# A change to a kernel

A Trainium2 kernel in Tile. Each change is traced through the code before it is run; then its result is given, and at the end why.

## The inputs

From the reference program:

~~~python
D_MODEL = 1024
BATCH = 1
SEQ = 512
DEPTH = 1
N_HEADS = 8
QK_NOPE_DIM = 64
QK_ROPE_DIM = 32
V_HEAD_DIM = 64
Q_LORA_RANK = 256
KV_LORA_RANK = 128
ATTN_WIDTH = N_HEADS * V_HEAD_DIM
CONV_WIDTH = 512
CONV_K = 3
N_BRANCH = 2
BRANCH_WIDTH = 512
D_FF = 2816
N_SUB = 3
ROPE_THETA = 10000.0
Q_BLOCK = 128
EPS = 1e-6
IN_COLS = Q_LORA_RANK + KV_LORA_RANK + QK_ROPE_DIM + 3 * CONV_WIDTH + N_BRANCH * D_MODEL
kernel_name = "hybrid_mla_shortconv_macaron_adaln"
_drawn_inputs = setup_inputs
def setup_inputs(seed: int = 0) -> dict:
    key = jax.random.key(seed)
    ks = jax.random.split(key, 20)
    f32 = jnp.float32
    def nrm(k, shape, fan_in):
        return jax.random.normal(k, shape, f32) * (fan_in ** -0.5)
    def gain(k, shape):
        return 1.0 + 0.02 * jax.random.normal(k, shape, f32)
    x = jax.random.normal(ks[0], (BATCH, SEQ, D_MODEL), f32)
    c = jax.random.normal(ks[1], (BATCH, D_MODEL), f32)
    offsets = jax.random.randint(ks[2], (BATCH, 1), 0, 1024, dtype=jnp.int32)
    positions = jnp.arange(SEQ, dtype=jnp.int32)[None, :] + offsets
    return {
        "x": x,
        "c": c,
        "positions": positions,
        "w_ada": nrm(ks[3], (DEPTH, D_MODEL, 3 * N_SUB * D_MODEL), D_MODEL),
        "b_ada": 0.01 * jax.random.normal(ks[4], (DEPTH, 3 * N_SUB * D_MODEL), f32),
        "norm_w": gain(ks[5], (DEPTH, N_SUB, D_MODEL)),
        "ffn_w13": nrm(ks[6], (DEPTH, 2, D_MODEL, 2 * D_FF), D_MODEL),
        "ffn_w2": nrm(ks[7], (DEPTH, 2, D_FF, D_MODEL), D_FF),
        "w_in": nrm(ks[8], (DEPTH, D_MODEL, IN_COLS), D_MODEL),
        "q_a_norm": gain(ks[9], (DEPTH, Q_LORA_RANK)),
        "w_uq": nrm(ks[10], (DEPTH, Q_LORA_RANK, N_HEADS * (QK_NOPE_DIM + QK_ROPE_DIM)), Q_LORA_RANK),
        "kv_a_norm": gain(ks[11], (DEPTH, KV_LORA_RANK)),
        "w_ukv": nrm(ks[12], (DEPTH, KV_LORA_RANK, N_HEADS * (QK_NOPE_DIM + V_HEAD_DIM)), KV_LORA_RANK),
        "q_norm_nope": gain(ks[13], (DEPTH, QK_NOPE_DIM)),
        "k_norm_nope": gain(ks[14], (DEPTH, QK_NOPE_DIM)),
        "q_norm_rope": gain(ks[15], (DEPTH, QK_ROPE_DIM)),
        "k_norm_rope": gain(ks[16], (DEPTH, QK_ROPE_DIM)),
        "conv_w": nrm(ks[17], (DEPTH, CONV_K, CONV_WIDTH), CONV_K),
        "w_branch": nrm(ks[18], (DEPTH, N_BRANCH, BRANCH_WIDTH, D_MODEL), BRANCH_WIDTH),
        "w_out": nrm(ks[19], (DEPTH, D_MODEL, D_MODEL), D_MODEL),
    }
def setup_inputs(seed=0):
    import zlib
    import numpy as np
    out = dict(_drawn_inputs(seed))
    spreads = {}
    factors = {'b_ada': 2.989,
     'q_a_norm': 8.0,
     'kv_a_norm': 8.0,
     'q_norm_nope': 8.0,
     'k_norm_nope': 8.0,
     'q_norm_rope': 8.0,
     'k_norm_rope': 8.0}
    for name, (base, spread) in spreads.items():
        noise = np.random.default_rng([zlib.crc32(name.encode()), seed]).standard_normal(out[name].shape)
        drawn = base * np.exp(spread * noise) if base else spread * noise
        out[name] = __import__('jax').numpy.asarray(drawn.astype(out[name].dtype))
    for name, factor in factors.items():
        out[name] = (out[name] * factor).astype(out[name].dtype)
    return out
~~~

## The kernel

This version passes the check below. Parts that the changes do not touch are left out, as marked.

~~~python
from contextlib import ExitStack
import concourse.bass as bass
import concourse.tile as tile
from concourse import mybir
from concourse._compat import with_exitstack
from concourse.masks import make_identity
F32 = mybir.dt.float32
F32R = mybir.dt.float32r
BF16 = mybir.dt.bfloat16
I32 = mybir.dt.int32
AF = mybir.ActivationFunctionType
ALU = mybir.AluOpType
AX = mybir.AxisListType
P = 128
T = 512
D = 1024
KD = D // P
NB = T // P
FF = 2816
NF = FF // P
# ... lines 21 to 24 left out
DV = 64
RQ = 256
RKV = 128
CW = 512
CPROJ = RQ + RKV + DR
# ... lines 30 to 37 stand in the diff
@with_exitstack
def tile_hybrid_block(ctx, tc, xT, pack0, pack1, pos, ada01, ada, w13f0, w13f1, w13a, w13b, w2, w_c, w_cg, w_uq, w_ukv,
                      w_br, w_out, out):
    nc = tc.nc
# ... lines 42 to 48 stand in the diff
        return psum.tile([P, T], F32, tag="mm", name=name, bufs=3)
# ... lines 50 to 67 stand in the diff
        raw = raw_load(src, n, name)
# ... lines 69 to 83 stand in the diff
    x_in = [block(f"x_in{g}") for g in range(2)]
    x = [x_in[k // 4][:, (k % 4) * T : (k % 4 + 1) * T] for k in range(KD)]
    w01 = [block(f"ada01_{j}") for j in range(2)]
    for k in range(KD):
        nc.sync.dma_start(out=x[k], in_=xT[k])
# ... lines 89 to 93 left out
    ones_c = const.tile([P, 2], F32, name="ones_c")
    nc.vector.memset(ones_c, 1.0)
# ... lines 96 to 110 left out
    def mod_col(v, j, n=1):
        return mod[:, 8 * v + j : 8 * v + j + n]
    def ada_finish(v, j, n, ps):
        s, which = divmod(v, 3)
        b = bada_sb[:, 8 * v + j : 8 * v + j + n]
        m = mod_col(v, j, n)
        nc.vector.tensor_tensor(out=m, in0=ps, in1=b, op=ALU.add)
        if which == 1:
            nc.vector.scalar_tensor_tensor(out=m, in0=m, scalar=1.0, in1=nw_sb[:, 8 * s + j : 8 * s + j + n],
                                           op0=ALU.add, op1=ALU.mult)
        elif which == 2:
            nc.vector.tensor_scalar(out=m, in0=m, scalar1=0.5, scalar2=None, op0=ALU.mult)
    def scale_add(acc, src, k, first):
        c = c_act[:, k : k + 1]
        if first:
            nc.vector.tensor_scalar(out=acc, in0=src, scalar1=c, scalar2=None, op0=ALU.mult)
        else:
            nc.vector.scalar_tensor_tensor(out=acc, in0=src, scalar=c, in1=acc, op0=ALU.mult, op1=ALU.add)
    def ada_first(j):
        if j == len(w01):
            w01.append(block(f"ada01_{j}"))
            nc.sync.dma_start(out=w01[j], in_=ada01[j])
# ... lines 133 to 145 stand in the diff
            if j and i == 0:
                for a in range(n):
                    nc.scalar.activation(out=t[:, a], in_=w[:, ks.start + a, 0, :], func=AF.Copy,
                                         scale=c_act[:, ks.start + a : ks.start + a + 1])
            else:
                nc.gpsimd.tensor_tensor(out=t[:, :n], in0=w[:, ks, 0, :], op=ALU.mult,
                                        in1=c_act[:, ks].unsqueeze(2).to_broadcast([P, n, P]))
        if j:
            nc.gpsimd.tensor_tensor(out=pr[0], in0=pr[0], in1=pr[1], op=ALU.add)
        for n in (2, 1)[: 2 if j else 1]:
            nc.gpsimd.tensor_tensor(out=pr[0][:, :n], in0=pr[0][:, :n], in1=pr[0][:, n : 2 * n], op=ALU.add)
        sums = [[(pr[0][:, i, :], ones_c[:, 0:1]) for i in range(n)], []]
        for i, (v, ks) in enumerate(chains):
            if ks:
                sums[v].append((acc[:, i * P : (i + 1) * P], ones_c[:, 0:1]))
        left = [range(n0, KD - np_), range(nd, KD)]
        for v in (1, 0):
            ops = [(w[:, k, v, :], c_act[:, k : k + 1]) for k in left[v]] + sums[v]
            for i, (lhs, col) in enumerate(ops):
                nc.tensor.matmul(ps[:, v : v + 1], lhs, col, start=i == 0, stop=i == len(ops) - 1)
# ... lines 166 to 180 stand in the diff
            return
        cs = tmp.tile([P, KD], F32, tag="ada_c", name=f"ada_c{v}")
        for i in range(2):
            pt = aux(f"ps_ada{v}_{i}")
            for j in range(4):
                nc.tensor.transpose(pt[:, j * P : (j + 1) * P], ada_acc[v][i][:, j * P : (j + 1) * P], ident)
            nc.vector.tensor_reduce(out=cs[:, 4 * i : 4 * i + 4], in_=pt.rearrange("p (j t) -> p j t", t=P), op=ALU.add, axis=AX.X)
        ada_finish(v, 0, KD, cs)
    ada_todo = [(v, k) for v in range(2, 9) for k in range(KD)]
# ... lines 190 to 205 stand in the diff
                a = self.acc[:, c0 : c0 + n]
                nc.vector.tensor_tensor(out=a, in0=a, in1=sq[:, c0 : c0 + n], op=ALU.add)
        def rstd(self, b0, nb):
# ... lines 209 to 218 stand in the diff
            nc.gpsimd.tensor_tensor(out=self.r[:, :nb], in0=v[:, :nb], in1=mhalf[:, :nb], op=ALU.pow)
        def spread(self, b0, nb):
            s = f"{self.sub}_{b0}"
            dg = slot(f"dg{s}")
            d3 = dg[:, : nb * P].rearrange("p (b t) -> p b t", t=P)
            nc.vector.tensor_tensor(out=d3, in0=ident.unsqueeze(1).to_broadcast([P, nb, P]),
                                    in1=self.r[:, :nb].unsqueeze(2).to_broadcast([P, nb, P]), op=ALU.mult)
            rb = aux(f"rb{s}")
            nc.tensor.matmul(rb[:, : nb * P], ones_m, dg[:, : nb * P], start=True, stop=True)
# ... lines 228 to 240 stand in the diff
            rb = self.spread(b0, nb)
            for k in range(KD):
                self.chunk(k, rb, b0 * P, nb * P)
                yield
# ... lines 245 to 255 stand in the diff
            nc.vector.scalar_tensor_tensor(out=o, in0=ps, scalar=mod_col(self.v, m), in1=self.xin[m][:, c0 : c0 + n],
                                           op0=ALU.mult, op1=ALU.add)
            nc.sync.dma_start(out=self.dst[m][:, c0 : c0 + n], in_=o)
    def stream(units):
        w = [units[0][0]()]
        yield
        for i, (_, emit) in enumerate(units):
            if i + 1 < len(units):
                w.append(units[i + 1][0]())
            yield from emit(w[i])
    def whole(name, src, n, rhs, done):
        def emit(w):
            ps = mm(f"p_{name}")
            for k in range(n):
                mm3(ps, w(k), rhs[k], k == 0, k == n - 1)
# ... lines 271 to 276 stand in the diff
        n_last = len(pace) // len(groups)
        jobs = [(m, 0, T) for m in range(KD - n_last)]
        jobs += [(m, c0, c0 + T // 2) for c0 in (0, T // 2) for m in range(KD - n_last, KD)]
        pace = iter(pace)
        kept = {}
        def unit(m, c0, c1, u):
            c, n = groups[u]
            def emit(w):
                if u == 0:
                    res.ps = mm(f"{name}_{m}_{c0}")
                if c0 and norm is not None:
                    for _ in range(next(pace)):
                        next(norm.steps, None)
                for k in range(n):
                    mm3(res.ps[:, c0:c1], w(k), cols(rhs[c + k], c0, c1 - c0), c + k == 0, c + k == len(rhs) - 1)
                yield
                if u < len(groups) - 1:
                    return
                res.put(m, res.ps[:, c0:c1], c0, c1 - c0)
                if norm is not None:
                    norm.add(m, c0, c1 - c0)
                    if m == KD - 1:
                        drain(norm.steps)
                        norm.steps = norm.prepare(c0 // P, (c1 - c0) // P)
            def load():
                if c0 == u == 0:
                    res.fetch(m)
                w = src(m)[:, c * P : (c + n) * P]
                if not keep or m < KD - n_last:
                    return weights(w, n * P, f"{name}{m}_{c0}_{u}")
                if c0 == 0:
                    b = block(f"{name}{m}", F32R)
                    kept[m] = b[:, : n * P], b[:, n * P : 2 * n * P]
                    split_to(*kept[m], raw_load(w, n * P, f"{name}{m}"))
                return lambda i: cols(kept[m], i * P, P)
            return (load, emit)
        return [unit(*j, u) for j in jobs for u in range(len(groups))]
# ... lines 314 to 331 stand in the diff
        nt = 2 * first
        wf = []
        wb = []
        def first_weights(k):
            n = T * 4 // (nt * P)
            if k % n == 0:
# ... lines 338 to 378 stand in the diff
        rope_tmp = block("rope_tmp")
        def rope_tile(i):
            return rope_tmp[:, 64 * i : 64 * i + 64].rearrange("p (b f) -> p b f", f=16)
        posf = rope_tmp[:, 448 : 448 + NB]
        nc.vector.tensor_copy(out=posf, in_=pos_i)
        ang = rope_tile(0)
        for b in range(NB):
            nc.vector.tensor_scalar(out=ang[:, b, :], in0=invf, scalar1=posf[:, b : b + 1], scalar2=None, op0=ALU.mult)
# ... lines 387 to 391 left out
        for name, quarter in (("sin", 0.0), ("cos", 0.25)):
            kk = rope_tile(1 + 3 * len(trig))
            nc.vector.tensor_scalar(out=kk, in0=ang, scalar1=1.0 / TWO_PI, scalar2=quarter, op0=ALU.mult, op1=ALU.add)
            nc.vector.tensor_scalar(out=kk, in0=kk, scalar1=MAGIC, scalar2=None, op0=ALU.add)
            nc.vector.tensor_scalar(out=kk, in0=kk, scalar1=MAGIC, scalar2=None, op0=ALU.subtract)
            r = rope_tile(2 + 3 * len(trig))
            nc.vector.scalar_tensor_tensor(out=r, in0=kk, scalar=-C1, in1=ang, op0=ALU.mult, op1=ALU.add)
            nc.vector.scalar_tensor_tensor(out=r, in0=kk, scalar=-C2, in1=r, op0=ALU.mult, op1=ALU.add)
            nc.vector.scalar_tensor_tensor(out=r, in0=kk, scalar=-C3, in1=r, op0=ALU.mult, op1=ALU.add)
            if quarter:
                nc.vector.tensor_scalar(out=r, in0=r, scalar1=TWO_PI / 4, scalar2=None, op0=ALU.add)
# ... lines 403 to 406 left out
        for nm, w in (("q", wqr_sb), ("k", wkr_sb)):
            for fn in ("cos", "sin"):
                tb = const.tile([P, NB, DR], F32, name=f"rt_{nm}{fn}")
                for j in range(2):
# ... lines 411 to 417 stand in the diff
    ada_first(0)
    rb0 = n0.spread(0, NB)
    def first_chunk(c0, k):
        if k + 1 < KD:
            ada_first(k + 1)
        n0.chunk(k, rb0)
# ... lines 424 to 431 stand in the diff
        hl = block(f"wc{u}", F32R)
        hl = hl[:, : 2 * CPROJ], hl[:, 2 * CPROJ : 4 * CPROJ]
        split_to(*hl, raw[:, : 2 * CPROJ])
        wc += [cols(hl, i * CPROJ, CPROJ) for i in range(2)]
# ... lines 436 to 439 left out
    def room():
        for t in wuq:
            yield t[:, 2 * 768 : 2 * 768 + 3 * P]
        t = block("cT", F32R)
        for i in range(5):
            yield cols((t,), i * 3 * P, 3 * P)[0]
        yield slot("cTl3", F32R)[:, : 3 * P]
    wuq = block("wuqh", F32R), block("wuql", F32R)
    cT_room = room()
    lat = {}
    def latent_products(b):
        ps = lat[b] = aux(f"pc{b}")
# ... lines 452 to 456 left out
        for i, (lo, hi) in enumerate(((0, RQ), (RQ, RQ + RKV), (RQ + RKV, CPROJ))):
# ... lines 458 to 462 left out
        for i, (lo, hi) in enumerate(((0, RQ), (RQ, RQ + RKV))):
# ... lines 464 to 467 left out
    def latent_transposed(b):
# ... lines 469 to 472 left out
        hl = tuple(next(cT_room) for z in "hl")
# ... lines 474 to 477 left out
    def qkv_weights():
        for k in range(2):
            raw = raw_load(w_uq[k], 768, f"wuq{k}")
# ... lines 481 to 487 left out
    def qkv_products(b):
# ... lines 489 to 499 left out
        for i, ps, n, d in ((1, pkn, 512, DN), (0, pqn, 512, DN), (2, pqr, 256, DR)):
            sq = slot(f"sqq{b}_{i}")
# ... lines 502 to 507 left out
    def qkv_transposed(b):
# ... lines 509 to 518 left out
        for nm, src, dst, nh in (("q", qr, q_s, H), ("k", kr_raw[:, b : b + 1, :], k_s, 1)):
# ... lines 520 to 531 left out
        for g in range(2):
            for nm, src, w in (("k", k_s, wk96), ("q", q_s, wq96)):
# ... lines 534 to 536 left out
                if nm == "k":
                    hi, lo = cols(kT[g], b * T, T)
                else:
                    hi, lo = (qb_[:, (2 * g + z) * T : (2 * g + z + 1) * T] for z in range(2))
# ... lines 541 to 544 left out
    class Bank:
        def __init__(self, b, g, h0, nh):
            self.b, self.g, self.h0, self.nh, self.n, self.s = b, g, h0, nh, (b + 1) * P, f"{b}_{g}_{h0}"
        def softmax(self):
# ... lines 549 to 564 left out
            for i in range(nh):
                nc.scalar.activation(out=p_sb[:, i * n : (i + 1) * n], in_=ps[:, i * n : (i + 1) * n], func=AF.Exp,
                                     bias=nmax[:, i : i + 1], accum_out=sm[:, i : i + 1])
# ... lines 568 to 573 left out
        def transpose(self):
            pt = aux(f"pt{self.s}")
            m = self.nh * self.n
            for j in range(m // P):
                nc.tensor.transpose(pt[:, j * P : (j + 1) * P], self.p_sb[:, j * P : (j + 1) * P], ident)
            self.pT = tuple(slot(f"pT{z}{self.s}", F32R) for z in "hl")
            split_to(*cols(self.pT, 0, m), pt[:, :m])
# ... lines 581 to 596 left out
    def gate(g, m, rhs, done):
# ... lines 598 to 608 left out
    def conv(j):
        t = []
        def copy(ps):
            t.append(slot2(f"xv_sb{j}"))
            nc.scalar.copy(out=t[0], in_=ps)
# ... lines 614 to 629 left out
    def in_halves(x_part, g_part):
        (name_x, src_x, done_x), (name_g, src_g, done_g) = x_part, g_part
        w, ps = [None, None], [None, None]
        def part(i, c0, c1):
            for k in range(KD):
                mm3(ps[i][:, c0:c1], w[i](k), cols(n1.h[k], c0, c1 - c0), k == 0, k == KD - 1)
                if k % 4 == 3:
                    if c0 and k == KD - 1:
                        (done_x, done_g)[i](ps[i])
                    if c0 or k == KD - 1:
                        yield
        def emit_x(wx):
            w[0], ps[0] = wx, mm(f"p_{name_x}")
            yield from part(0, 0, T // 2)
        def emit_g(wg):
            w[1], ps[1] = wg, mm(f"p_{name_g}")
            yield from part(1, 0, T // 2)
            yield from part(0, T // 2, T)
            yield from part(1, T // 2, T)
        return [(lambda: weights(src_x, WMAX, name_x), emit_x), (lambda: weights(src_g, WMAX, name_g), emit_g)]
    conv_parts = [part for j in range(4) for part in conv(j)]
    under = stream(in_halves(*conv_parts[:2]) + [whole(name, src, KD, n1.h, done) for name, src, done in conv_parts[2:]]
                   + [u for m in range(KD) for u in gate(1, m, oc, keep)])
    def fill(n):
# ... lines 654 to 660 stand in the diff
    drain(second)
    next(under)
    next(under)
    qkv_weights()
    latent_transposed(0)
    drain(latent_products(2))
    latent_transposed(1)
    qkv_products(0)
    drain(latent_products(3))
# ... lines 670 to 674 left out
    for b in range(NB):
        qkv_transposed(b)
        nh = (4, 2, 1, 1)[b]
        for i, (g, h0) in enumerate((g, h0) for g in range(2) for h0 in range(0, 4, nh)):
            bank = Bank(b, g, h0, nh)
# ... lines 680 to 693 left out
    oa_b = block("oah", F32R), block("oal", F32R)
    oas = [cols(oa_b, j * T, T) for j in range(4)]
    for j in range(4):
        oa = slot(f"oa{j}")
        nc.sync.dma_start(out=oa, in_=oad[j])
        split_to(*oas[j], oa)
    mg = [None] * KD
    def merge(m, y):
        yc = slot2(f"yc{m}")
        nc.sync.dma_start(out=yc, in_=ycd[m])
        nc.vector.tensor_tensor(out=y, in0=y, in1=yc, op=ALU.add)
        if m % 2 == 0:
            mb.append(block(f"mg{m}", F32R))
        z = (m % 2) * 2 * T
        mg[m] = mb[-1][:, z : z + T], mb[-1][:, z + T : z + 2 * T]
# ... lines 709 to 723 stand in the diff
    def a(name):
        return np.asarray(i[name])
    def cols(v, n):
        return v.reshape(n, P).T
    def kmajor(w, n):
        k = w.shape[0] // P
        return w.reshape(k, P, n, P).transpose(2, 1, 0, 3).reshape(n, P, k * P)
    w_in = a("w_in")[0]
    c0 = CPROJ
    conv_in, gates = w_in[:, c0 : c0 + 3 * CW], w_in[:, c0 + 3 * CW :]
    uq = a("w_uq")[0].reshape(2, P, H, DH)
    ukv = a("w_ukv")[0].reshape(P, H, DN + DV)
    w13 = a("ffn_w13")[0].reshape(2, KD, P, 2, NF, P)
# ... lines 737 to 743 stand in the diff
        return np.concatenate([v, np.ones(P - DN, v.dtype)])[:, None]
    inv_freq = np.float32(1.0) / (np.float32(10000.0) ** (np.arange(0, DR, 2, dtype=np.float32) / np.float32(DR)))
    w_ada = a("w_ada")[0].reshape(KD, P, 9, D)
    d = {
        "xT": a("x")[0].T.reshape(KD, P, T),
        "pack0": np.concatenate([cols(a("c")[0], KD), cols(a("b_ada")[0], 72), cols(a("norm_w")[0].reshape(-1), 24)], axis=1),
        "pack1": np.concatenate([rows(a("q_a_norm")[0]), rows(a("kv_a_norm")[0]),
                                 a("conv_w")[0].T.reshape(4, P, 3).transpose(1, 0, 2).reshape(P, 12),
                                 rows(a("q_norm_rope")[0]), rows(a("k_norm_rope")[0]), rows(inv_freq),
                                 head(a("q_norm_nope")[0]), head(a("k_norm_nope")[0])], axis=1),
        "pos": cols(a("positions")[0], NB),
        "ada01": w_ada[:, :, :2].reshape(KD, P, 2, KD, P).transpose(3, 1, 0, 2, 4).reshape(KD, P, 2 * D),
        "ada": w_ada[:, :, 2:].reshape(4, 2, P, 7, D).transpose(3, 0, 2, 1, 4),
        "w13f0": pairs(0, 0, FIRST[0]),
        "w13f1": pairs(1, 0, FIRST[1]),
        "w13a": tiles(0, FIRST[0]),
        "w13b": tiles(1, FIRST[1]),
        "w2": np.stack([kmajor(a("ffn_w2")[0, j], KD) for j in range(2)]),
        "w_c": w_in[:, :c0].reshape(4, 2, P, c0).transpose(0, 2, 1, 3).reshape(4, P, 2 * c0),
# ... lines 763 to 769 left out
def kernel(**inputs):
# ... lines 771 to 777 left out
    for name, a in _layouts(inputs).items():
        arrays[f"in_{name}_dram"] = a
        args.append(nc.dram_tensor(f"in_{name}_dram", a.shape, _mybir.dt.from_np(a.dtype), kind="ExternalInput").ap())
    args.append(nc.dram_tensor("out_0_dram", _OUT, _mybir.dt.float32, kind="ExternalOutput").ap())
# ... lines 782 to 786 left out
~~~

## The check

Each version is built for the chip and then run in the instruction-level simulator with its race detector on. The run must end, and the outputs must be finite and agree with the reference within bounds. A version can fail by a data race, a semaphore race, a deadlock, NaN or inf, wrong values, a read of memory that it has not written, or a refusal by the build. The simulator fills memory that was never written with NaN and refuses most reads of bytes that still belong to an earlier tile. Tile gives a tile its slot at its first write; tiles of one tag take their slots in the order in which the code first writes them, while other ready work may be reordered; a deadlock over slots is found when the kernel is built. The race detector takes semaphore waits and drains, with what follows from them, as order. Queue order serves between TensorE's matmuls and transposes, except in the row-tile case below; on another engine it does not order a compute instruction's write after an earlier compute instruction's read, whatever the distance. It also counts as data races, when nothing orders them, two engines on one PSUM bank and 32-partition quadrant, reads included; two matmuls from different row tiles of one tiling mode into one bank and quadrant; and two Pool instructions in which different Q7 cores both read or both write the same 16 partitions, the cores being counted from each operand's start partition. A wait on an engine's compute instruction covers its earlier compute instructions. Most reads of SBUF or PSUM bytes last written under another tensor's name are refused, padding included.

## Change 1, to the kernel above

~~~diff
--- before.py
+++ after.py
@@ -30,8 +30,15 @@
 EPS = 1e-6
 SCALE = float(DH) ** -0.5
 WMAX = 1024
+NBLOCK = 17
+BUFS = {"ffn": {"slot": 5, "wide": 10, "sum": 4}, "mixer": {"slot": 11, "slot2": 4, "wr": 4, "wh": 4, "wl": 4}}
 WSUB = 512
-FIRST = (3, 2)
+FIRST = (2, 2)
+HALF = T // 2
+PHASES = (((0, 6), (6, 14), (14, 22)), ((0, 8), (8, 16), (16, 22)))
+PRODUCTS = (("Z3", "T3", 1, 0), ("G1", "B11", 0, 0), ("U2", "T4", 1, 1), ("Z1", "t1", 0, 1),
+            ("Z2", "T2", 1, 0), ("G2", "B21", 0, 0), ("Z4", "B22", 0, 1))
+OPERANDS = {"B11": (0, 0), "B12": (0, 1), "B21": (0, 2), "B22": (0, 3), "t1": (1, 0), "T3": (1, 1), "T2": (1, 2), "T4": (1, 3)}
 PACK0 = (0, 8, 80, 104)
 PACK1 = (0, RQ + RKV, 396, 428, 460, 476, 477, 478)
 FILL = (4, (1, 1, 1, 0), (2, 1, 1, 1), (3, 2, 3, 3))
@@ -42,7 +49,6 @@
     const = ctx.enter_context(tc.tile_pool(name="const", bufs=1))
     act = ctx.enter_context(tc.tile_pool(name="act", bufs=1))
     tmp = ctx.enter_context(tc.tile_pool(name="tmp", bufs=2))
-    wp = ctx.enter_context(tc.tile_pool(name="wp", bufs=1))
     psum = ctx.enter_context(tc.tile_pool(name="psum", bufs=1, space=bass.MemoryType.PSUM))
     dram = ctx.enter_context(tc.tile_pool(name="dram", bufs=1, space=bass.MemoryType.DRAM))
     def mm(name):
@@ -50,18 +56,33 @@
     def aux(name):
         return psum.tile([P, T], F32, tag="aux", name=name, bufs=5)
     def block(name, dt=F32):
-        return act.tile([P, 4 * T], dt, tag="block", name=name, bufs=13)
+        return act.tile([P, 4 * T], dt, tag="block", name=name, bufs=NBLOCK)
+    section = {}
+    def enter(kind):
+        if section:
+            section["ctx"].close()
+        section["ctx"] = ctx.enter_context(ExitStack())
+        section["kind"] = kind
+        section["pool"] = section["ctx"].enter_context(tc.tile_pool(name=kind + str(section.setdefault("n", 0)), bufs=1, reuse_waits="tile"))
+        section["n"] += 1
+    def short(tag, n, name, dt=F32):
+        return section["pool"].tile([P, n], dt, tag=tag, name=name, bufs=BUFS[section["kind"]][tag])
     def slot(name, dt=F32):
-        return act.tile([P, T], dt, tag="slot", name=name, bufs=11)
+        return short("slot", T, name, dt)
     def slot2(name, dt=F32):
-        return act.tile([P, T], dt, tag="slot2", name=name, bufs=4)
+        return short("slot2", T, name, dt)
+    def wide(name, dt=F32):
+        return short("wide", WMAX, name, dt)
+    enter("ffn")
+    def halved(t):
+        return t[:, :T], t[:, T:]
     def cols(pair, c0, n):
         return tuple(t[:, c0 : c0 + n] for t in pair)
     def split_to(hi, lo, src):
         nc.scalar.copy(out=hi, in_=src)
         nc.vector.tensor_tensor(out=lo, in0=src, in1=hi.bitcast(F32), op=ALU.subtract)
     def raw_load(src, n, name):
-        raw = wp.tile([P, WMAX], F32, tag="wr", name=f"wr_{name}", bufs=4)
+        raw = wide(f"wr_{name}") if section["kind"] == "ffn" else short("wr", WMAX, f"wr_{name}")
         nc.sync.dma_start(out=raw[:, :n], in_=src)
         return raw
     def weights(src, n, name):
@@ -69,15 +90,15 @@
         parts = []
         for c0 in range(0, n, WSUB):
             m = min(WSUB, n - c0)
-            hi = wp.tile([P, WSUB], F32R, tag="wh", name=f"wh_{name}_{c0}", bufs=4)
-            lo = wp.tile([P, WSUB], F32R, tag="wl", name=f"wl_{name}_{c0}", bufs=4)
+            hi = short("wh", WSUB, f"wh_{name}_{c0}", F32R)
+            lo = short("wl", WSUB, f"wl_{name}_{c0}", F32R)
             split_to(hi[:, :m], lo[:, :m], raw[:, c0 : c0 + m])
             parts.append((hi, lo))
         return lambda i: cols(parts[i * P // WSUB], i * P % WSUB, P)
-    def mm3(ps, a, b, first, last):
-        nc.tensor.matmul(ps, a[0], b[0], start=first, stop=False)
-        nc.tensor.matmul(ps, a[0], b[1], start=False, stop=False)
-        nc.tensor.matmul(ps, a[1], b[0], start=False, stop=last)
+    def mm3(ps, a, b, first, last, parts=False):
+        nc.tensor.matmul(ps, a[0], b[0], start=first, stop=False, skip_group_check=parts)
+        nc.tensor.matmul(ps, a[0], b[1], start=False, stop=False, skip_group_check=parts)
+        nc.tensor.matmul(ps, a[1], b[0], start=False, stop=last, skip_group_check=parts)
     pk0 = const.tile([P, PACK0[-1]], F32, name="pk0")
     nc.sync.dma_start(out=pk0, in_=pack0)
     c_sb, bada_sb, nw_sb = (pk0[:, i:j] for i, j in zip(PACK0, PACK0[1:]))
@@ -133,13 +154,14 @@
         w = w01[j].rearrange("p (k v c) -> p k v c", v=2, c=P)
         ps = aux(f"ps01_{j}")
         nd, n0, np_ = (6, 3, 4) if j == 0 else (7, 0, 8)
-        acc = slot2(f"acc01_{j}")
+        acc = wide(f"acc01_{j}")
         chains = [(1, range(0, nd, 2)), (1, range(1, nd, 2)), (0, range(n0))]
         for n in range(4):
             for i, (v, ks) in enumerate(chains):
                 if n < len(ks):
                     scale_add(acc[:, i * P : (i + 1) * P], w[:, ks[n], v, :], ks[n], n == 0)
-        pr = [slot(f"pr01_{j}_{i}").rearrange("p (k c) -> p k c", c=P) for i in range((np_ + 3) // 4)]
+        prs = wide(f"pr01_{j}")
+        pr = [prs[:, i * T : (i + 1) * T].rearrange("p (k c) -> p k c", c=P) for i in range((np_ + 3) // 4)]
         for i, t in enumerate(pr):
             ks = slice(KD - np_ + 4 * i, min(KD, KD - np_ + 4 * i + 4))
             n = ks.stop - ks.start
@@ -166,15 +188,14 @@
         for v in (1, 0):
             ada_finish(v, j, 1, ps[:, v : v + 1])
     ada_acc = {}
-    ada_raw = [None]
     def ada_unit(v, k):
-        if k % 2 == 0:
-            raw = block(f"ada_{v}_{k}")
-            nc.sync.dma_start(out=raw.rearrange("p (u c) -> p u c", u=2), in_=ada[v - 2, k // 2])
-            ada_raw[0] = raw
-        raw = ada_raw[0][:, k % 2 * D : (k % 2 + 1) * D]
+        raw = raw_load(ada[v - 2, k // 2][:, k % 2], D, f"ada_{v}_{k}")
         if k == 0:
-            ada_acc[v] = [slot(f"ada_acc{v}_{i}") for i in range(2)]
+            if section["kind"] == "ffn":
+                both = wide(f"ada_acc{v}")
+                ada_acc[v] = [both[:, i * T : (i + 1) * T] for i in range(2)]
+            else:
+                ada_acc[v] = [slot(f"ada_acc{v}_{i}") for i in range(2)]
         for i in range(2):
             scale_add(ada_acc[v][i], raw[:, i * T : (i + 1) * T], k, k == 0)
         if k < KD - 1:
@@ -190,16 +211,20 @@
     def ada_step(n):
         for _ in range(min(n, len(ada_todo))):
             ada_unit(*ada_todo.pop(0))
+    def chunks(tiles):
+        return [tiles[k // 4][:, (k % 4) * T : (k % 4 + 1) * T] for k in range(KD)]
     class Norm:
-        def __init__(self, sub, x):
-            self.sub, self.x, self.acc, self.last, self.steps = sub, x, None, {}, iter(())
-            self.h = []
+        def __init__(self, sub, tiles):
+            self.sub, self.acc, self.steps = sub, None, iter(())
+            self.tiles = tiles
+            self.h, self.pairs, self.tsums = [], [], []
+        @property
+        def x(self):
+            return chunks(self.tiles)
         def add(self, k, c0=0, n=T):
             sq = slot(f"sq{self.sub}_{k}_{c0}")
             nc.scalar.activation(out=sq[:, c0 : c0 + n], in_=self.x[k][:, c0 : c0 + n], func=AF.Square)
-            if k == KD - 1 and self.sub:
-                self.last[c0] = sq
-            elif k == 0:
+            if k == 0:
                 self.acc = act.tile([P, T], F32, tag="nacc", name=f"nacc{self.sub}", bufs=1)
                 nc.vector.tensor_copy(out=self.acc, in_=sq)
             else:
@@ -209,10 +234,8 @@
             s = f"{self.sub}_{b0}"
             ps = aux(f"ps_ss{s}")
             for b in range(nb):
-                parts = [self.acc] + [self.last[c] for c in (b0 * P,) if c in self.last]
-                for i, t in enumerate(parts):
-                    nc.tensor.matmul(ps[:, b : b + 1], t[:, (b0 + b) * P : (b0 + b + 1) * P], ones_c[:, 0:1],
-                                     start=i == 0, stop=i == len(parts) - 1)
+                nc.tensor.matmul(ps[:, b : b + 1], self.acc[:, (b0 + b) * P : (b0 + b + 1) * P], ones_c[:, 0:1],
+                                 start=True, stop=True)
             v = tmp.tile([P, NB], F32, tag="nv", name=f"nv{s}")
             nc.vector.tensor_scalar(out=v[:, :nb], in0=ps[:, :nb], scalar1=1.0 / D, scalar2=EPS, op0=ALU.mult, op1=ALU.add)
             self.r = tmp.tile([P, NB], F32, tag="nr", name=f"nr{s}")
@@ -228,13 +251,40 @@
             return rb
         def chunk(self, k, rb, c0=0, n=T):
             if len(self.h) == k:
-                self.h.append(tuple(act.tile([P, T], F32R, tag=f"h{z}{k}", name=f"h{z}{self.sub}_{k}") for z in "hl"))
+                if k % 2 == 0:
+                    self.pairs.append(block(f"h{self.sub}_{k}", F32R))
+                b, o = self.pairs[-1], k % 2 * T
+                self.h.append((b[:, o : o + T], b[:, 2 * T + o : 3 * T + o]))
             hi, lo = cols(self.h[k], c0, n)
             g, sh = mod_col(3 * self.sub + 1, k), mod_col(3 * self.sub, k)
-            t = slot(f"ht{self.sub}_{k}_{c0}")[:, :n]
-            nc.vector.scalar_tensor_tensor(out=t, in0=self.x[k][:, c0 : c0 + n], scalar=g, in1=rb[:, :n], op0=ALU.mult, op1=ALU.mult)
-            nc.scalar.activation(out=hi, in_=t, func=AF.Identity, bias=sh)
-            nc.vector.scalar_tensor_tensor(out=lo, in0=t, scalar=sh, in1=hi.bitcast(F32), op0=ALU.add, op1=ALU.subtract)
+            x = self.x[k][:, c0 : c0 + n]
+            if self.sub == 1:
+                t = slot(f"ht{self.sub}_{k}_{c0}")[:, :n]
+                nc.vector.scalar_tensor_tensor(out=t, in0=x, scalar=g, in1=rb[:, :n], op0=ALU.mult, op1=ALU.mult)
+                nc.scalar.activation(out=hi, in_=t, func=AF.Identity, bias=sh)
+                nc.vector.scalar_tensor_tensor(out=lo, in0=t, scalar=sh, in1=hi.bitcast(F32), op0=ALU.add, op1=ALU.subtract)
+                return
+            nc.vector.scalar_tensor_tensor(out=x, in0=x, scalar=g, in1=rb[:, :n], op0=ALU.mult, op1=ALU.mult)
+            nc.scalar.activation(out=hi, in_=x, func=AF.Identity, bias=sh)
+            nc.scalar.activation(out=x, in_=x, func=AF.Identity, bias=sh)
+            nc.vector.tensor_tensor(out=lo, in0=x, in1=hi.bitcast(F32), op=ALU.subtract)
+        def sums(self, i):
+            h = self.raw(i)
+            q = h.rearrange("p (q n) -> p q n", n=HALF)
+            t = wide(f"T{self.sub}_{i}")
+            t4 = t.rearrange("p (q n) -> p q n", n=HALF)
+            nc.vector.tensor_tensor(out=t4[:, 0:2], in0=q[:, 0:2], in1=q[:, 1:4:2], op=ALU.subtract)
+            nc.vector.tensor_tensor(out=t4[:, 2], in0=t4[:, 0], in1=q[:, 3], op=ALU.add)
+            nc.vector.tensor_tensor(out=t4[:, 3], in0=q[:, 2], in1=t4[:, 2], op=ALU.subtract)
+            b = block(f"T{self.sub}_{i}", F32R)
+            split_to(b[:, :WMAX], b[:, WMAX:], t)
+            self.tsums.append(b)
+        def raw(self, i):
+            return self.tiles[i // 2][:, i % 2 * WMAX : (i % 2 + 1) * WMAX]
+        def operand(self, name, i):
+            which, q = OPERANDS[name]
+            b = (self.pairs, self.tsums)[which][i]
+            return tuple(b[:, z * WMAX + q * HALF : z * WMAX + (q + 1) * HALF] for z in range(2))
         def prepare(self, b0, nb):
             self.rstd(b0, nb)
             yield
@@ -245,11 +295,15 @@
     class Residual:
         def __init__(self, i, prev, v_gate, dst):
             self.i, self.prev, self.v, self.dst = i, prev, v_gate, dst
-            self.tiles = [block(f"x{i}_{g}") for g in range(2)]
-            self.x = [self.tiles[k // 4][:, (k % 4) * T : (k % 4 + 1) * T] for k in range(KD)]
-            self.xin = {}
+            self.xin, self.part, self.tiles = {}, {}, [None, None]
+        def room(self):
+            self.tiles[:] = [block(f"x{self.i}_{g}") for g in range(2)]
+            self.x = chunks(self.tiles)
         def fetch(self, m):
-            self.xin[m] = slot2(f"xin{self.i}_{m}")
+            if section["kind"] == "ffn":
+                self.xin[m], self.part[m] = halved(wide(f"xin{self.i}_{m}"))
+            else:
+                self.xin[m] = slot2(f"xin{self.i}_{m}")
             nc.sync.dma_start(out=self.xin[m], in_=self.prev[m])
         def put(self, m, ps, c0=0, n=T):
             o = self.x[m][:, c0 : c0 + n]
@@ -271,6 +325,7 @@
                 if k % 4 == 3:
                     if k == n - 1:
                         done(ps)
+                        ada_step(1)
                     yield
         return (lambda: weights(src, n * P, name), emit)
     def out_rows(name, src, groups, rhs, res, norm, pace, keep=False):
@@ -314,18 +369,39 @@
     def drain(steps):
         for _ in steps:
             pass
-    def ffn(i, norm, spans, chunk, ada_per_pair, res, next_norm, pace):
-        a_pieces = [None] * NF
+    def run(jobs):
+        w = {}
+        drain(jobs[0][0](w))
+        for i, (_, body) in enumerate(jobs):
+            after = {}
+            steps = jobs[i + 1][0](after) if i + 1 < len(jobs) else iter(())
+            for _ in body(w):
+                next(steps, None)
+            drain(steps)
+            w = after
+    def split_wide(w, src, names, name):
+        n = src.shape[1]
+        if n <= T:
+            hl = wide(f"{name}_hl", F32R)
+            hi, lo = hl[:, :n], hl[:, T : T + n]
+        else:
+            hi, lo = wide(f"{name}_h", F32R)[:, :n], wide(f"{name}_l", F32R)[:, :n]
+        split_to(hi, lo, src)
+        m = n // len(names)
+        for i, q in enumerate(names):
+            w[q] = cols((hi, lo), i * m, m)
+    def ffn(i, norm, spans, chunk, res, next_norm, pace):
+        a_pieces = {}
         ab = []
-        def evac(f, pg, pu):
+        yd = [dram.tile([KD, P, T], F32, name=f"yd{i}_{z}") for z in range(2)]
+        def evac(f, gate, up):
             if f % 2 == 0:
                 ab.append(block(f"a{i}_{f}", F32R))
             o = (f % 2) * 2 * T
             hl = ab[-1][:, o : o + T], ab[-1][:, o + T : o + 2 * T]
-            sg = slot(f"sg{i}_{f}")
-            nc.scalar.activation(out=sg, in_=pg, func=AF.Silu)
             av = slot(f"av{i}_{f}")
-            nc.vector.tensor_tensor(out=av, in0=sg, in1=pu, op=ALU.mult)
+            nc.scalar.activation(out=av, in_=gate, func=AF.Silu)
+            nc.vector.tensor_tensor(out=av, in0=av, in1=up, op=ALU.mult)
             split_to(*hl, av)
             a_pieces[f] = hl
         first = FIRST[i]
@@ -338,41 +414,140 @@
                 wb.append((block(f"wfh{i}_{k}", F32R), block(f"wfl{i}_{k}", F32R)))
             wf.append(cols(wb[-1], (k % n) * nt * P, nt * P))
             raw = raw_load((w13f0, w13f1)[i][k], nt * P, f"wf{i}_{k}")[:, : nt * P]
-            hi, lo = wf[k]
-            nc.scalar.copy(out=hi, in_=raw)
-            n = nt * P if i or k == 0 else 4 * P
-            nc.vector.tensor_tensor(out=lo[:, :n], in0=raw[:, :n], in1=hi[:, :n].bitcast(F32), op=ALU.subtract)
-            if n < nt * P:
-                nc.gpsimd.tensor_tensor(out=lo[:, n:], in0=raw[:, n:], in1=hi[:, n:].bitcast(F32), op=ALU.subtract)
-        units = []
-        pair = {}
-        for f in range(first, NF):
-            def gate_done(ps, f=f):
-                pair[f] = ps
-            def up_done(ps, f=f):
-                evac(f, pair[f], ps)
-                ada_step(ada_per_pair)
-            units.append(whole(f"g{i}_{f}", (w13a, w13b)[i][f - first, 0], KD, norm.h, gate_done))
-            units.append(whole(f"u{i}_{f}", (w13a, w13b)[i][f - first, 1], KD, norm.h, up_done))
-        units += out_rows(f"w2{i}", lambda m: w2[i, m], [(0, 8), (8, 8), (16, 6)], a_pieces, res, next_norm, pace)
-        rest = stream(units)
-        ps = [(aux if t < (3, 2)[i] else mm)(f"pf{i}_{t}") for t in range(nt)]
+            split_to(*wf[k], raw)
+        def pair_job(f):
+            src = (w13a, w13b)[i][f - first]
+            name = f"{i}_{f}"
+            def prep(w):
+                sa, sb = block(f"sa{name}"), block(f"sb{name}")
+                nc.sync.dma_start(out=sa[:, T : 3 * T], in_=src[:, : 2 * T])
+                nc.sync.dma_start(out=sb[:, T : 3 * T], in_=src[:, 2 * T :])
+                a, b = (s.rearrange("p (q n) -> p q n", n=T) for s in (sa, sb))
+                nc.vector.tensor_tensor(out=a[:, 0:4:3], in0=a[:, 1:3], in1=b[:, 2:3].to_broadcast([P, 2, T]), op=ALU.add)
+                split_wide(w, sa[:, : 2 * T], ("Z3", "G1"), f"w0_{name}")
+                yield
+                nc.vector.tensor_tensor(out=b[:, 0], in0=a[:, 3], in1=a[:, 1], op=ALU.add)
+                split_wide(w, sa[:, 2 * T :], ("U2", "Z1"), f"w1_{name}")
+                yield
+                nc.vector.tensor_tensor(out=b[:, 3], in0=b[:, 0], in1=b[:, 1], op=ALU.add)
+                split_wide(w, sb[:, : 2 * T], ("Z2", "G2"), f"w2_{name}")
+                yield
+                split_wide(w, sb[:, 3 * T :], ("Z4",), f"w3_{name}")
+            def body(w):
+                banks = mm(f"g{name}"), aux(f"u{name}")
+                gate, up = banks
+                halves = [[t[:, :HALF], t[:, HALF:]] for t in banks]
+                def product(j):
+                    wn, bn, bank, half = PRODUCTS[j]
+                    for c in range(KD // 2):
+                        mm3(halves[bank][half], cols(w[wn], c * P, P), norm.operand(bn, c), j < 2 and c == 0, c == KD // 2 - 1, True)
+                product(0)
+                s = short("sum", 3 * HALF, f"s{name}")
+                nc.scalar.copy(out=s[:, T:], in_=halves[1][0])
+                product(1)
+                yield
+                product(2)
+                product(3)
+                nc.scalar.copy(out=s[:, :T], in_=gate)
+                yield
+                product(4)
+                u = short("sum", 3 * HALF, f"u{name}")
+                y = slot(f"y{name}")[:, :HALF]
+                nc.vector.tensor_tensor(out=y, in0=halves[1][0], in1=s[:, :HALF], op=ALU.subtract)
+                nc.vector.tensor_tensor(out=u[:, HALF:].rearrange("p (q n) -> p q n", n=HALF),
+                                        in0=y.unsqueeze(1).to_broadcast([P, 2, HALF]),
+                                        in1=s[:, HALF:].rearrange("p (q n) -> p q n", n=HALF), op=ALU.subtract)
+                nc.vector.tensor_tensor(out=u[:, :HALF], in0=halves[1][1], in1=y, op=ALU.add)
+                product(5)
+                yield
+                product(6)
+                nc.vector.tensor_tensor(out=halves[0][1], in0=halves[0][1], in1=u[:, T:], op=ALU.subtract)
+                evac(f, gate, u[:, :T])
+                yield
+            return prep, body
+        def down_job(phase, m, c0, c1, n_last):
+            f0, f1 = PHASES[i][phase]
+            n = f1 - f0
+            final = phase == len(PHASES[i]) - 1
+            name = f"d{i}_{phase}_{m}_{c0}"
+            def prep(w):
+                if c0 == 0 and m == 0 and final:
+                    res.room()
+                if c0 == 0 and final:
+                    res.fetch(m)
+                    part[m] = res.part[m]
+                elif c0 == 0 and phase:
+                    part[m] = slot(f"y{name}")
+                if c0 == 0 and phase:
+                    nc.sync.dma_start(out=part[m], in_=yd[(phase - 1) % 2][m])
+                if c0 == 0 and final:
+                    nc.vector.scalar_tensor_tensor(out=res.xin[m], in0=part[m], scalar=mod_col(res.v, m), in1=res.xin[m],
+                                                   op0=ALU.mult, op1=ALU.add)
+                src = w2[i, m][:, f0 * P : f1 * P]
+                if m < KD - n_last:
+                    split_wide(w, raw_load(src, n * P, name)[:, : n * P], ("w",), name)
+                elif c0 == 0:
+                    b = block(name, F32R)
+                    kept[m] = b[:, : n * P], b[:, WMAX : WMAX + n * P]
+                    split_to(*kept[m], raw_load(src, n * P, name)[:, : n * P])
+                yield
+            def body(w):
+                ps = mm(name)
+                wt = w.get("w") or kept[m]
+                if c0 and next_norm is not None:
+                    for _ in range(next(pace_of)):
+                        next(next_norm.steps, None)
+                for k in range(n):
+                    for h0 in range(c0, c1, HALF):
+                        mm3(ps[:, h0 : h0 + HALF], cols(wt, k * P, P), cols(a_pieces[f0 + k], h0, HALF),
+                            k == 0 and h0 == c0, k == n - 1 and h0 == c1 - HALF)
+                    if k == n // 2:
+                        yield
+                if not final:
+                    y = part[m] if phase else slot(f"y{name}")
+                    if phase:
+                        nc.vector.tensor_tensor(out=y, in0=ps, in1=y, op=ALU.add)
+                    else:
+                        nc.scalar.copy(out=y, in_=ps)
+                    nc.sync.dma_start(out=yd[phase % 2][m], in_=y)
+                    if i == 0:
+                        ada_step(2 if m % 2 == phase % 2 else 1)
+                else:
+                    res.put(m, ps[:, c0:c1], c0, c1 - c0)
+                    if next_norm is not None:
+                        next_norm.add(m, c0, c1 - c0)
+                        if m == KD - 1:
+                            drain(next_norm.steps)
+                            next_norm.steps = next_norm.prepare(c0 // P, (c1 - c0) // P)
+                yield
+            return prep, body
+        part, kept = {}, {}
+        pace_of = iter(pace)
+        jobs = []
+        for p, (f0, f1) in enumerate(PHASES[i]):
+            jobs += [pair_job(f) for f in range(max(f0, first), f1)]
+            n_last = len(pace) if p == len(PHASES[i]) - 1 else 0
+            jobs += [down_job(p, m, 0, T, n_last) for m in range(KD - n_last)]
+            jobs += [down_job(p, m, c0, c0 + HALF, n_last) for c0 in (0, HALF) for m in range(KD - n_last, KD)]
+        ps = [(aux if t < 2 else mm)(f"pf{i}_{t}") for t in range(nt)]
         for c0, c1 in spans:
             for k in range(KD):
-                if c1 == T and k == KD - 2:
-                    next(rest)
                 if len(wf) < KD:
                     first_weights(k)
                 chunk(c0, k)
                 for t in range(nt):
-                    mm3(ps[t][:, c0:c1], cols(wf[k], t * P, P), cols(norm.h[k], c0, c1 - c0), k == 0, k == KD - 1)
+                    for h0 in range(c0, c1, HALF):
+                        mm3(ps[t][:, h0 : h0 + HALF], cols(wf[k], t * P, P), cols(norm.h[k], h0, HALF),
+                            k == 0 and h0 == c0, k == KD - 1 and h0 == c1 - HALF)
+        for k in range(KD // 2):
+            norm.sums(k)
         for f in range(first):
             evac(f, ps[2 * f], ps[2 * f + 1])
         if i == 0:
             nc.sync.dma_start(out=pk1, in_=pack1)
             nc.sync.dma_start(out=pos_i, in_=pos)
             rope_tables()
-        drain(rest)
+        run(jobs)
     rope_tab = {}
     def rope_tables():
         nc.vector.tensor_scalar(out=wq96, in0=wq96, scalar1=SCALE, scalar2=None, op0=ALU.mult)
@@ -411,7 +586,7 @@
                     nc.gpsimd.tensor_tensor(out=tb[:, :, 16 * j : 16 * j + 16], in1=trig[fn], op=ALU.mult,
                                             in0=w[:, 16 * j : 16 * j + 16].unsqueeze(1).to_broadcast([P, NB, 16]))
                 rope_tab[nm, fn] = tb
-    n0 = Norm(0, x)
+    n0 = Norm(0, x_in)
     for k in range(KD):
         n0.add(k)
     n0.rstd(0, NB)
@@ -424,8 +599,10 @@
     x1d = dram.tile([KD, P, T], F32, name="x1d")
     x2d = dram.tile([KD, P, T], F32, name="x2d")
     r1 = Residual(1, xT, 2, x1d)
-    n1 = Norm(1, r1.x)
-    ffn(0, n0, ((0, T),), first_chunk, 3, r1, n1, (0, 1, 1, 2, 2, 2, 1, 0, 0))
+    n1 = Norm(1, r1.tiles)
+    ffn(0, n0, ((0, T),), first_chunk, r1, n1, (0, 2, 3, 3))
+    next(n1.steps)
+    enter("mixer")
     wc = []
     for u in range(4):
         raw = raw_load(w_c[u], 2 * CPROJ, f"wc{u}")
@@ -654,7 +831,6 @@
         for _ in range(n):
             next(under, None)
     drain(latent_products(0))
-    next(n1.steps)
     second = latent_products(1)
     next(second)
     drain(n1.steps)
@@ -709,15 +885,17 @@
         split_to(*mg[m], y)
     mb = []
     r2 = Residual(2, x1d, 5, x2d)
-    n2 = Norm(2, r2.x)
+    r2.room()
+    n2 = Norm(2, r2.tiles)
     units = [u for m in range(KD) for u in gate(0, m, oas, merge)]
     units += out_rows("wo", lambda m: w_out[m], [(0, KD)], mg, r2, n2, (1, 1, 3), True)
     drain(stream(units))
+    enter("ffn")
     def second_chunk(c0, k):
         for _ in range((0, 0, 1, 2, 2, 2, 2, 2)[k] if c0 == 0 else 0):
             next(n2.steps, None)
     r3 = Residual(3, x2d, 8, out)
-    ffn(1, n2, ((0, T // 2), (T // 2, T)), second_chunk, 0, r3, None, (0, 0, 0))
+    ffn(1, n2, ((0, HALF), (HALF, T)), second_chunk, r3, None, (0,))
 _OUT = (KD, P, T)
 def _layouts(i):
     import numpy as np
@@ -737,7 +915,8 @@
     def pairs(j, f0, f1):
         return w13[j][..., f0:f1, :].transpose(0, 1, 3, 2, 4).reshape(KD, P, 2 * (f1 - f0) * P)
     def tiles(j, f0):
-        return w13[j][..., f0:, :].transpose(3, 2, 1, 0, 4).reshape(NF - f0, 2, P, D)
+        w = w13[j][..., f0:, :].reshape(4, 2, P, 2, NF - f0, P).transpose(4, 2, 3, 1, 0, 5)
+        return np.stack([w[:, :, g, z] for g, z in ((0, 0), (1, 1), (0, 1), (1, 0))], axis=2).reshape(NF - f0, P, 2 * D)
     def rows(v):
         return np.broadcast_to(v, (P, v.size))
     def head(v):
~~~

### Trace

1. Hunks in diff order.
   - Constants: `NBLOCK = 17`, `BUFS`, `FIRST = (2, 2)`, `PHASES`, `PRODUCTS`, `OPERANDS`.
   - Pools: `wp` goes. Section pools hold `slot`, `slot2`, `wide`, `sum`, `wr`, `wh`, `wl`. `block` grows from 13 to 17.
   - `mm3` gains `skip_group_check`.
   - `ada_first` and `ada_unit` take `wide` tiles or section slots.
   - `Norm`: `h` moves into blocks, x is overwritten in place, `sums` is new, `last` goes.
   - `Residual`: tiles come from `room()`.
   - `whole` calls `ada_step(1)`.
   - `ffn`: seven products per pair, down projection in three phases through DRAM `yd`.
   - Call sites: `next(n1.steps)` moves ahead of `enter("mixer")`. `tiles` has a new layout.

2. Space. Before: block 104 + slot 22 + slot2 8 + h tiles 32 + nacc 2 + wr 16 + wh 8 + wl 8 = 200 KiB. FFN section now: 136 + 10 (slot) + 40 (wide) + 12 (sum) + 2 = 200 KiB. Mixer section: 136 + 22 + 8 + 16 + 8 + 8 + 2 = 200 KiB. The total is equal and the const tiles are unchanged, provided a closed section's space is reused, which is what `section["ctx"].close()` does.

3. Weight layout. `reshape(4, 2, P, 2, NF - f0, P)` makes k = 2c + z, and the stack order is A11, A22, A12, A21, each 512 wide. With `sa[:, T:3T]` and `sb[:, T:3T]` loaded, a1 = A11, a2 = A22, b1 = A12, b2 = A21. `a[:, 0:4:3]` receives A11+A21 and A22+A21. Then b0 = A11+A21+A22 and b3 = b0+A12. So Z3 = A11+A21, G1 = A11, U2 = A22, Z1 = A21+A22, Z2 = b0, G2 = A12, Z4 = b3. Every slice read was written in the same prep.

4. Right operands. `raw(i)` holds chunks 2i and 2i+1, so q0..q3 = B11, B12, B21, B22. `sums` gives t1 = B11−B12, T3 = B12−B22, T2 = B11−B12+B22, T4 = B21−T2. `pairs` keeps hi in columns 0–1023 and lo from 1024 (`b[:, 2 * T + o : 3 * T + o]`), which matches `z * WMAX + q * HALF`.

5. Does the algebra close? Write P0..P6 for the products.
   - y = P0+P4−P1 = A21·B11 + A22·(B11−B12+B22).
   - `u[:, :HALF]` = P2+y = A21·B11 + A22·B21, the up first half.
   - y−P3 = A21·B12 + A22·B22, the up second half.
   - y−P0 = P4−P1. P3+P6−(P4−P1) = A11·B12 + A12·B22, the gate second half.
   - P1+P5 is the gate first half.
   
   `s[:, :T]` is copied after products 1 and 3, before 5 and 6, so it is (P1, P3), and `s[:, T:]` is P0. All four quadrants are right.

6. PSUM bits. Product 0 starts in bank 1 and product 1 in bank 0 (`j < 2 and c == 0`). The Trainium skill's PSUM page says a `first_mm` clears the whole bank's bits in the written quadrants, and a later write without it overwrites where the bit is clear. Products 2 and 3 land on cleared columns 256–511 and overwrite; 4, 5 and 6 accumulate. No second start falls in an open bank. The vector write of `halves[0][1]` comes after product 6 and no matmul follows in that tile. Its operands are one PSUM and one SBUF input, which VectorE allows.

7. Half-width loops in `pf` and the down jobs: start only at `h0 == c0`, k 0; the other half finds clear bits. In FFN 1 the second span starts again at column 256; the first half is complete by then and only its bits are cleared. Could the group check object without `parts`? One start and one stop per bank for each span or down job, in program order, is consistent with a bank-wide group, but the check's code is not printed.

8. `wide`, 10 slots, pair pipeline. A pair holds 2+2+2+1 = 7. `run` advances prep f+1 after each body yield: after products 0 and 1 it asks for two (9 live at most), and by then w0 can be freed; after 2 and 3 two more, with w1 free; and so on. Between phases 0 and 1, `ada_acc3` holds one: 12 units run in phase 0, so v=2 ends and v=3 has four. Peak is then 7+2+1 = 10, with earlier products still able to release. Entering phase 1's down jobs: 5 left + 1 + raw and hi/lo 3 = 9. Entering the final phase: 5 + xin, raw, hi, lo = 9. In the split jobs four xin tiles stay, plus a raw. No circular wait.

9. `block`, 17 slots, FFN 0: x_in 2, wf 4, pairs 4, T 4 = 14, then a0_0 and `rope_tmp` make 16, with x_in and wf released by already written instructions. Pair phase: 8 + a at most 4 + sa/sb 2+2 = 16. Final: a 4 + x1 2 + kept 4 + n1 pairs 4 = 14. Mixer end: mg 4 + oa 2 + n1 4 + x2 2 = 12, then kept 3 and n2 pairs as oa and n1 drain. FFN 1 peaks alike. n1's four blocks account for 13 to 17 in the mixer.

10. Do tiles outlive their section? `ada_step` in FFN 0: 12 units in phase 0 and 12 in phase 1, 24 = v 2, 3, 4 exactly, so no `wide` accumulator crosses `enter("mixer")`. Remaining are v 5..8, 32 units. `whole` runs 10 conv units plus the units `gate` returns. Its lines are left out; a projection of n1.h for the gate and one of `rhs` by w_br make two per m, 32 in all, so 42. With only one it would be 26 and v=8 would be incomplete. The call `for u in gate(...)` iterates several units, so the first reading is taken. `last` is gone, so no `sq` slot crosses either.

11. Mixer slots: two accumulators now occupy part of the 11. The live count in `softmax` and its neighbours is left out, so a margin cannot be formed. Each accumulator group is released after eight units, in program order.

12. In-place x. n0 overwrites x_in; `r1.prev` is DRAM xT. n2 overwrites r2's tiles after `put` has issued the DMA to x2d; Tile orders that write after the DMA's read. Second-half columns are squared by `add` before the second `prepare` touches them. `self.tiles[:] =` fills the same list that `Norm` holds, before the first `add`.

13. DRAM partials. Phase p writes `yd[p % 2][m]`, phase p+1 reads `yd[(p - 1) % 2]` by its own index: yd[0] then yd[1]. `part` is loaded before the scalar_tensor_tensor into xin, and `put` adds ps·mod to it, so all three phases are gated. mod v=2 finishes in phase 0. Kept weights are written at c0 = 0 and used at both; `pace` of 4 gives four `next(pace_of)` calls, FFN 1's single entry one.

14. Norm steps over the boundaries: `next(n1.steps)` performs only rstd, with tmp and PSUM; spread and chunks then draw from the mixer pool. n2's 1+8 steps fit within the 11 that `second_chunk` grants.

15. Weighing: algebra, bits, slot counts and section lifetimes close. The riskiest new access is the accumulation into `halves[bank][half]` after an intermediate read; it closes with `j < 2 and c == 0`. What remains is the unseen mixer slot load and the group check. The forecast is a pass.

Verdict before the run: it passes the check (chance of passing: 84 in 100).

### Result

The version passed the check.

## Why change 1 passed

A near version deadlocked:

~~~text
DeadlockException: Deadlock detected!
Tile qT1_5531 (needed by I-5544, InstActivation from kernel.py::716) is waiting for a slot of tag 'block' of pool 'act' (bufs=16); all of that tag's slots are held by cT_4995, h1_0_4615, h1_2_4654, h1_4_4693, h1_6_4702, kTh0_4779, kTh1_4781, kTl0_4780, kTl1_4782, och_4784, ocl_4785, vh_4777, vl_4778, wukv_4776, wuqh_4774, wuql_4775.
Tile wr_br1_1_6332 (needed by I-6333, InstDMACopy from kernel.py::84) is waiting for a slot of tag 'wr' of pool 'mixer1' (bufs=4); all of that tag's slots are held by wr_ada_6_0_6078, wr_ada_6_1_6201, wr_ada_6_2_6269, wr_ada_6_3_6306.
[cut]
~~~

From that version to this one (the hunks that bear on the fault; 11 others are left out):

~~~diff
--- before.py
+++ after.py
@@ -31,6 +31,6 @@
 SCALE = float(DH) ** -0.5
 WMAX = 1024
-NBLOCK = 16
-BUFS = {"ffn": {"slot": 6, "wide": 10, "sum": 5}, "mixer": {"slot": 13, "slot2": 4, "wr": 4, "wh": 4, "wl": 4}}
+NBLOCK = 17
+BUFS = {"ffn": {"slot": 5, "wide": 10, "sum": 4}, "mixer": {"slot": 11, "slot2": 4, "wr": 4, "wh": 4, "wl": 4}}
 WSUB = 512
 FIRST = (2, 2)
~~~

It held by one slot in the mixer's `block` tag. The kernel before the change passed with 13 `block` slots and kept h in separate `h{z}{k}` tags of `act`. The change moves h into blocks: `self.pairs.append(block(f"h{self.sub}_{k}", F32R))` runs at even k, so four blocks, `h1_0` to `h1_6`, live through the mixer. 13 + 4 = 17, which is `NBLOCK = 17`.

The near version had 16. Its message lists exactly 16 holders: cT 1, h1 4, kT 4, och/ocl 2, vh/vl 2, wukv 1, wuqh/wuql 2. `qT1` is the seventeenth and gets no slot. The rule comes from the message: a tile waits while all of its tag's slots are held. The `wr` wait, `wr_br1_1` behind four `wr_ada_6` tiles, is likely a consequence of that stall; its link to `qT1` is cut.

The slot, 8 KiB per partition, was paid for in part in the same lines. Mixer `slot` goes from 13 to 11, which frees 4 KiB; FFN `slot` goes from 6 to 5 and `sum` from 5 to 4, which frees 5 KiB. What covers the rest is not printed. Both sections then total 200 KiB beside the const and small tiles.

On a chip. No chip run of this version is shown, and a pass in the simulator leaves that open.

The trace in hindsight. The forecast was right. Step 9 decided it: "n1's four blocks account for 13 to 17 in the mixer" is the exact margin that the near version lacks. One clause of step 13 is false: FFN 1 makes no `next(pace_of)` call, because its `next_norm` is `None` and the call stands under `if c0 and next_norm is not None:`. Its one `pace` entry only sets `n_last` to 1, so the slip does no harm. Step 9's FFN sums leave out the `ada01` blocks that precede them, and it took the mixer's 13 from the earlier constant because the attention lines are left out. Step 10 guessed two units per m in `gate`; the message fits that, since 10 conv units and 2 for m = 0 make 12, and `ada_6_3` is the twelfth unit of v 5 onward. The pass settles step 7's doubt about the group check and step 11's about mixer slots, in the build and simulator only. The algebra of steps 3 to 5 recounts correctly.

To carry over. When a change moves long-lived tiles from their own tags into a shared tag, add their number to that tag's old peak in every section they live through, and compare the sum with its `bufs`.
